# A change to a kernel

A Trainium2 kernel in Tile. Each change is traced through the code before it is run; then its result is given, and at the end why.

## The inputs

From the reference program:

~~~python
D_MODEL = 1024
BATCH = 1
SEQ = 256
DEPTH = 1
N_HEADS = 16
HEAD_DIM = 64
ATTN_WIDTH = N_HEADS * HEAD_DIM
KV_LATENT = 128
IDX_HEADS = 8
IDX_DIM = 64
TOPK_MAX = 256
Q_BLOCK = 128
RNN_WIDTH = 1024
RNN_BLOCKS = 16
RNN_BLOCK_DIM = RNN_WIDTH // RNN_BLOCKS
CONV_WIDTH = 4
LRU_C = 8.0
NORM_EPS = 1e-6
SPLITS = (ATTN_WIDTH, KV_LATENT, IDX_HEADS * IDX_DIM, IDX_DIM, IDX_HEADS, ATTN_WIDTH, RNN_WIDTH, RNN_WIDTH, 2 * D_MODEL)
IN_WIDTH = sum(SPLITS)
ROPE_THETA = 500000.0
MLA_HEADS = 8
MLA_NOPE = 64
MLA_ROPE = 32
MLA_V = 64
KV_LORA = 4 * MLA_V
Q_LORA = 3 * KV_LORA
ATTN_Q_BLOCK = 128
MOBA_HEADS = 8
MOBA_HD = 64
MOBA_ROT = MOBA_HD // 4
MOBA_BLOCK = 256
MOBA_TOPK = 3
MOBA_Q_CHUNK = 32
N_GROUPS = 4
EXPERTS_PER_GROUP = 8
N_EXPERTS = N_GROUPS * EXPERTS_PER_GROUP
EXPERT_TOPK = 2
EXPERT_FF = 256
EXPERT_BLOCK = 256
IN_WIDTH_2 = sum(IN_SPLITS)
_drawn_inputs = setup_inputs
def setup_inputs(seed=0):
    out = dict(first_inputs(seed))
    for name, value in second_inputs(seed + 1).items():
        if name != "x":
            out[name + "_2"] = value
    return out
def setup_inputs(seed=0):
    import zlib
    import numpy as np
    out = dict(_drawn_inputs(seed))
    spreads = {}
    factors = {'b_merge': 8.0,
     'kv_norm_gain': 8.0,
     'idx_ln_bias': 3.736,
     'conv_b': 2.815,
     'b_rg_a': 30.679,
     'b_rg_x': 8.0,
     'attn_norm_2': 7.525,
     'q_norm_2': 8.0,
     'kv_norm_2': 6.637,
     'b_router_group_2': 64.0,
     'final_norm_2': 21.599,
     'ffn_norm_2': 8.0,
     'b_router_expert_2': 21.76}
    for name, (base, spread) in spreads.items():
        noise = np.random.default_rng([zlib.crc32(name.encode()), seed]).standard_normal(out[name].shape)
        drawn = base * np.exp(spread * noise) if base else spread * noise
        out[name] = jnp.asarray(drawn.astype(out[name].dtype))
    for name, factor in factors.items():
        out[name] = (out[name] * factor).astype(out[name].dtype)
    return out
~~~

## The kernel

This version passes the check below. Parts that the changes do not touch are left out, as marked.

~~~python
from contextlib import ExitStack
import numpy as np
import concourse.bass as bass
import concourse.tile as tile
from concourse import mybir
from concourse._compat import with_exitstack
F32 = mybir.dt.float32
F32R = mybir.dt.float32r
I32 = mybir.dt.int32
AF = mybir.ActivationFunctionType
ALU = mybir.AluOpType
AX = mybir.AxisListType
PSUM = bass.MemoryType.PSUM
P = 128
T = 256
D = 1024
EPS = 1e-6
NEG = -1e30
TAKEN = -3e38
SLOT = 32
FILL = -2e38
NBIG, NMO, NS2, SPARE, POOLDIV = 19, 4, 7, 0, 3
KW = 5
SLOPES = [2.0 ** (-0.5 * (h + 1)) for h in range(16)]
PIECES = [("A", 1600), ("qi0", 2048), ("qi1", 2048), ("xr0", 2048), ("rg", 1024)]
# ... lines 26 to 32 left out
PIECES += [(f"{_n}{i}", 2048) for _n in ("qb", "kb", "vb") for i in range(2)]
PIECES += [(_n, 2048) for _n in ("g2a0", "g2a1", "oa0", "g2a2", "g2a3", "oa1")]
PIECES += [(f"g2b{i}", 2048) for i in range(4)] + [("ob0", 2048), ("ob1", 2048)]
PIECES += [(f"w2{i}", 2048) for i in range(4)]
DENSE = [n for n, _ in PIECES]
for _q in range(9):
    if _q < 8:
        PIECES += [(f"gu{_q}_{k}", 2048) for k in range(8)]
    if _q:
        PIECES += [(f"dn{_q - 1}_{h}", 2048) for h in range(4)]
QUARTERS = [(0, T), (T, T), (2 * T, T), (3 * T, T)]
LAST = [(0, T), (T, T), (2 * T, T), (3 * T, P), (3 * T + P, P)]
COLS = dict(PIECES)
OFFS = {}
_o = 0
for _n, _c in PIECES:
    OFFS[_n] = _o
    _o += P * _c
WTOTAL = _o
V_NORM, V_BM, V_CW, V_CB, V_BA, V_BX, V_FIN = 0, 8, 24, 56, 64, 72, 80
V_GF, V_GA2, V_QN, V_KN, V_FFN, V_HS = 88, 96, 104, 110, 112, 120
NV = 128
R_KV, R_LG, R_LB, R_RB = 0, 128, 192, 256
NR = 292
C_ID, C_TRI, C_IOTA = 0, 128, 256
NCA = 288
B_CM, B_DIST, B_RA, B_RB = 0, 256, 512, 640
NCB = 704
@with_exitstack
def tile_two_blocks(ctx: ExitStack, tc: tile.TileContext, w, xT_d, vecs_d, rows_d, consa_d, consb_d, wr_d, lam_d, out_d):
    nc = tc.nc
    cst = ctx.enter_context(tc.tile_pool(name="cst", bufs=1))
    s2p = ctx.enter_context(tc.tile_pool(name="s2p", bufs=NS2))
    tiny = ctx.enter_context(tc.tile_pool(name="tiny", bufs=4))
    bigp = ctx.enter_context(tc.tile_pool(name="bigp", bufs=NBIG))
    hl_stack, right_stack = ExitStack(), ExitStack()
    hlp = [hl_stack.enter_context(tc.tile_pool(name="hlp", bufs=4)), right_stack.enter_context(tc.tile_pool(name="hl2", bufs=2, side="right"))]
    dn = right_stack.enter_context(tc.tile_pool(name="dn", bufs=1, side="right"))
    psum_stack = ExitStack()
    psp = psum_stack.enter_context(tc.tile_pool(name="psp", bufs=2, space=PSUM))
    live = [0]
    def gone(n):
        live[0] -= n
    def big(name, dt=F32, cols=2048):
        live[0] += 1
        return slot(name, dt, cols)
    def slot(name, dt=F32, cols=2048):
        return bigp.tile([P, cols], dt, tag="big", name=name)
    def big3(name, dt=F32, m=8):
        return big(name, dt).rearrange("p (m t) -> p m t", m=m)
    def s2(name, dt=F32, cols=512):
        return s2p.tile([P, cols], dt, tag="s2", name=name)
    def tn(n, name, dt=F32):
        return tiny.tile([P, n], dt, tag=f"tn{n}", name=name)
    def mmp(name):
        return psp.tile([P, 512], F32, tag="mm", name=name, bufs=3)
    def pst(name):
        return psp.tile([P, 512], F32, tag="t", name=name)
    def pso(name="po"):
        return psp.tile([P, 512], F32, tag="o", name=name, bufs=1)
    raw = {}
    order = [n for n, _ in PIECES]
    emitted = [0]
    def load(n, t, c0=0, c1=None):
        c = COLS[n]
        c1 = c1 or c
        nc.sync.dma_start(t[:, c0:c1], w[OFFS[n]:OFFS[n] + P * c].rearrange("(p c) -> p c", p=P)[:, c0:c1])
    ring = []
    extra = []
    opened = []
    def more_slots(stack, name, n, side):
        stack.close()
        pool = ctx.enter_context(tc.tile_pool(name=name, bufs=n, side=side, reuse_waits="tile"))
        extra.extend([pool] * n)
        opened.extend([pool] * n)
    def alloc(name):
        i = emitted[0] - len(DENSE)
        if i < 0:
            return slot(name)
        if len(ring) < NBIG - 1 + NMO:
            ring.append(extra.pop() if extra else bigp)
        return ring[i % (NBIG - 1 + NMO)].tile([P, 2048], F32, tag="big", name=name)
    def ensure(upto):
        while emitted[0] <= upto:
            n = order[emitted[0]]
            raw[n] = alloc("w_" + n)
            if n in ("qi0", "dn7_3"):
                load(n, raw[n], 0, 1024)
                load(n, raw[n], 1024, 2048)
            else:
                load(n, raw[n])
            emitted[0] += 1
    def piece(name):
        i = order.index(name)
        ensure(max(i + 1, min(i - 1 + NBIG - live[0] - SPARE + len(opened), len(DENSE) - 1 + NBIG - 1 + len(opened))))
        return raw[name]
    xT = big3("xT")
    vecs = cst.tile([P, NV], F32, name="vecs")
    consa = cst.tile([P, NCA], F32, name="consa")
    consb = dn.tile([P, NCB], F32, name="consb")
    rows = cst.tile([P, NR], F32, name="rows")
    raw["A"] = slot("w_A")
    emitted[0] = 1
    for i in range(4):
        nc.sync.dma_start(xT[:, 2 * i:2 * i + 2, :], xT_d[:, 2 * i:2 * i + 2, :])
        if i == 0:
            nc.sync.dma_start(vecs, vecs_d)
        load("A", raw["A"], 400 * i, 400 * i + 400)
    ident = consa[:, C_ID:C_ID + P]
    tri = consa[:, C_TRI:C_TRI + P]
    iota = consa[:, C_IOTA:C_IOTA + 32]
    cm = consb[:, B_CM:B_CM + T]
    dist = consb[:, B_DIST:B_DIST + T]
    ones = cst.tile([P, P], F32, name="ones")
    nc.vector.memset(ones, 1.0)
    nc.scalar.activation(cst.tile([P, 1], F32, name="warm"), ones[:, 0:1], AF.Exp)
    pwarm = mmp("pwarm")
    for _ in range(5):
        nc.tensor.matmul(pwarm[:, 0:P], ones, vecs[:, 0:P], start=True, stop=True)
    ropeA = consb[:, B_RA:B_RA + 128].rearrange("p (b c) -> p b c", b=2)
    ropeB = consb[:, B_RB:B_RB + 64].rearrange("p (b c) -> p b c", b=2)
    def vec(base, m):
        return vecs[:, base + m:base + m + 1]
    def rsqrt(v, n, y=None):
        if y is None:
            y = tn(n, "rs_y")
        t = tn(n, "rs_t")
        vh = tn(n, "rs_v")
        nc.vector.tensor_scalar(y.bitcast(I32), v.bitcast(I32), -0.5, float(0x5F3759DF), ALU.mult, ALU.add)
        nc.vector.tensor_scalar(vh, v, -0.5, None, ALU.mult)
        for _ in range(3):
            for i in range(n):
                nc.vector.scalar_tensor_tensor(t[:, i:i + 1], y[:, i:i + 1], vh[:, i:i + 1], y[:, i:i + 1], ALU.mult, ALU.mult)
            nc.vector.scalar_tensor_tensor(y, t, 1.5, y, ALU.add, ALU.mult)
        return y
    todo = []
    def tick(n=1):
        for _ in range(n):
            if todo:
                for f in todo.pop(0):
                    f()
    nsplit = [0]
    def split(view, nk, width, eng=None):
        hl = (hlp[1] if len(hlp) > 1 and nsplit[0] % 3 == 0 else hlp[0]).tile([P, 1024], F32R, tag="hl", name="hl")
        n = nk * width
        h, l = (hl[:, o:o + n].rearrange("p (k c) -> p k c", k=nk) for o in (0, 512))
        nsplit[0] += 1
        e = eng or (nc.gpsimd if nsplit[0] % POOLDIV == 0 else nc.vector)
        nc.scalar.activation(h, view, AF.Copy)
        e.tensor_tensor(l, view, h.bitcast(F32), ALU.subtract)
        return h, l
    def mm3(out, ah, al, bh, bl, ks, first=True, last=True):
        n = 3 * len(ks)
        i = 0
        for k in ks:
            for l_, r_ in ((ah, bh), (ah, bl)):
                nc.tensor.matmul(out, l_(k), r_(k), start=first and i == 0, stop=last and i == n - 1)
                i += 1
        for k in ks:
            nc.tensor.matmul(out, al(k), bh(k), start=first and i == 0, stop=last and i == n - 1)
            i += 1
    def at(t, off=0):
        return lambda k: t[:, off + k, :]
    def dense_fm(ps, name, rh, rl, nk=8, width=T, c0=0, late=False):
        wv = piece(name)[:, :nk * width].rearrange("p (k c) -> p k c", k=nk)
        def part(j, q):
            c = c0 + j * P
            h, l = split(wv[:, 4 * q:4 * q + 4, c:c + P], 4, P)
            return ps[:, j * T:(j + 1) * T], (lambda k: h[:, k - 4 * q, :]), (lambda k: l[:, k - 4 * q, :]), rh, rl
        if late:
            for j in range(2):
                mm3(*part(j, 0), range(4), j == 0, False)
            tick()
            parts = [part(j, 1) for j in range(2)]
            for ks in ((4, 5), (6, 7)):
                for j in range(2):
                    mm3(*parts[j], ks, False, j == 1 and ks[0] == 6)
        else:
            nq = nk // 4
            for j in range(2):
                for q in range(nq):
                    mm3(*part(j, q), range(4 * q, 4 * q + 4), q == 0, q == nq - 1)
                if j == 0:
                    tick()
    def dense_tm(pss, name, ah, al, nk=8, width=T):
        wv = piece(name)[:, :nk * width].rearrange("p (k c) -> p k c", k=nk)
        n = min(512 // width, nk)
        one = pss[0] is pss[1]
        for q in range(0, nk, n):
            h, l = split(wv[:, q:q + n, :], n, width)
            for b in range(2):
                mm3(pss[b][:, (b * T if one else 0):][:, :width],
                    lambda k: ah[:, k, b * P:(b + 1) * P], lambda k: al[:, k, b * P:(b + 1) * P],
                    lambda k: h[:, k - q, :], lambda k: l[:, k - q, :], range(q, q + n),
                    q == 0 and (b == 0 or not one), q + n == nk and (b == 1 or not one))
            if q + n == nk // 2:
                tick()
    def bcast_s(col, tag, name):
        pt = pst("pb")
        dg = s2("dg")
        for b in range(2):
            nc.vector.tensor_scalar(dg[:, b * P:(b + 1) * P], ident, col[:, b:b + 1], None, ALU.mult)
            nc.tensor.matmul(pt[:, b * P:(b + 1) * P], ones, dg[:, b * P:(b + 1) * P], start=True, stop=True)
        t = dn.tile([P, T], F32, tag=tag, name=name)
        nc.vector.tensor_copy(t, pt[:, :T])
        return t
    def token_sums(groups):
        pt = pst("pts")
        for i, sqs in enumerate(groups):
            for b in range(2):
                for n, sq in enumerate(sqs):
                    nc.tensor.matmul(pt[:, 2 * i + b:2 * i + b + 1], sq[:, b * P:(b + 1) * P], ones[:, 0:1], start=n == 0, stop=n == len(sqs) - 1)
        return pt
    def bc2(t, m):
        return t.unsqueeze(1).to_broadcast([P, m, T])
    def v3(t, m=2):
        return t[:, :m * T].rearrange("p (m t) -> p m t", m=m)
    def split_out(dst_h, dst_l, src):
        nc.scalar.activation(dst_h, src, AF.Copy)
        nc.vector.tensor_tensor(dst_l, src, dst_h.bitcast(F32), ALU.subtract)
    BLK = ((0, P), (P, 3 * P))
    def attend(q_of, k_of, mask, scales, v_of, done):
        pr = []
        pT = []
        def logits():
            pss = [psp.tile([P, 512], F32, tag="s", name="ps_s") for _ in range(2)]
            for b, (c0, c1) in enumerate(BLK):
                for hd in range(2):
                    nc.tensor.matmul(pss[hd][:, c0:c1], q_of(hd, b), k_of(hd, c1 - c0), start=True, stop=True)
            for hd in range(2):
                ps = pss[hd]
                lg = s2("lg")
                mx = tn(2, "mx")
                sm = tn(2, "sm")
                for b, (c0, c1) in enumerate(BLK):
                    nc.vector.tensor_tensor_reduce(lg[:, c0:c1], ps[:, c0:c1], mask[b], -scales[hd], 3e38, ALU.add, ALU.min, mx[:, b:b + 1])
                    nc.scalar.activation(lg[:, c0:c1], lg[:, c0:c1], AF.Exp, bias=mx[:, b:b + 1], scale=-1.0, accum_out=sm[:, b:b + 1])
                nc.vector.reciprocal(sm, sm)
                for b, (c0, c1) in enumerate(BLK):
                    nc.vector.tensor_scalar(lg[:, c0:c1], lg[:, c0:c1], sm[:, b:b + 1], None, ALU.mult)
                pr.append(lg)
        def transposes():
            for hd in range(2):
                pt = pst("pt")
                for i in range(3):
                    nc.tensor.transpose(pt[:, i * P:(i + 1) * P], pr[hd][:, i * P:(i + 1) * P], ident)
                t = s2("pT")
                nc.scalar.activation(t[:, :3 * P], pt[:, :3 * P], AF.Copy)
                pT.append(t)
        def values():
            po = pso()
            for hd in range(2):
                o = po[64 * hd:64 * hd + 64, :]
                nc.tensor.matmul(o[:, 0:T], v_of(hd, 0), pT[hd][:, 0:T], start=True, stop=False)
                nc.tensor.matmul(o[:, P:T], v_of(hd, 1), pT[hd][:, T:3 * P], start=False, stop=True)
            done(po)
        return logits, transposes, values
    def pairs(units):
        st = [[units[0][0]]]
        for m, u in enumerate(units):
            st += [[units[m + 1][0]] if m + 1 < len(units) else [], [u[1]], [u[2]]]
        return [x for x in st if x]
    xh = big3("xh", F32R)
    xl = big3("xl", F32R)
    sqf = big("sqf")
    wA = raw["A"][:, :1600].rearrange("p (k c) -> p k c", k=8)
    pA = [psp.tile([P, 512], F32, tag="s", name="pA") for _ in range(2)]
    for q in range(4):
        for k in range(2 * q, 2 * q + 2):
            nc.scalar.activation(xh[:, k, :], xT[:, k, :], AF.Copy, scale=vec(V_NORM, k))
            nc.vector.scalar_tensor_tensor(xl[:, k, :], xT[:, k, :], vec(V_NORM, k), xh[:, k, :].bitcast(F32), ALU.mult, ALU.subtract)
        h, l = split(wA[:, 2 * q:2 * q + 2, :], 2, 200, nc.vector)
        for b in range(2):
            mm3(pA[b][:, 0:200],
                lambda k: xh[:, 2 * q + k, b * P:(b + 1) * P], lambda k: xl[:, 2 * q + k, b * P:(b + 1) * P],
                lambda k: h[:, k, :], lambda k: l[:, k, :], range(2), q == 0, q == 3)
        x2k = xT[:, 2 * q:2 * q + 2, :]
        sqk = sqf[:, 512 * q:512 * q + 512]
        if q < 3:
            nc.gpsimd.tensor_tensor(v3(sqk), x2k, x2k, ALU.mult)
        else:
            nc.scalar.activation(v3(sqk), x2k, AF.Square)
        if q:
            nc.gpsimd.tensor_tensor(sqf[:, 0:512], sqf[:, 0:512], sqk, ALU.add)
    ensure(1)
    nc.sync.dma_start(consa, consa_d)
    ensure(2)
    nc.sync.dma_start(rows, rows_d.partition_broadcast(P))
    ensure(3)
    nc.sync.dma_start(consb, consb_d)
    xhk, xlk = at(xh), at(xl)
    misc = big("misc")
    qi = misc[:, 0:1024].rearrange("p (m t) -> p m t", m=4)
    ctok = misc[:, 1024:1280].rearrange("p (b c) -> p b c", b=2)
    kdup = misc[:, 1280:1536].rearrange("p (b c) -> p b c", b=2)
    cT = misc[:, 1536:1792]
    kT = misc[:, 1792:2048]
    s_tok = cst.tile([P, 2], F32, name="s_tok")
    w8 = cst.tile([P, 16], F32, name="w8")
    def input_scale():
        pt = token_sums([[sqf[:, 0:T], sqf[:, T:2 * T]]])
        v = tn(2, "v")
        nc.vector.tensor_scalar(v, pt[:, 0:2], 1.0 / D, EPS, ALU.mult, ALU.add)
        rsqrt(v, 2, s_tok)
        gone(1)
    def latent_and_key():
        zt = s2("zt")
        for b in range(2):
            nc.vector.tensor_scalar(zt[:, b * T:b * T + 200], pA[b][:, 0:200], s_tok[:, b:b + 1], None, ALU.mult)
        va = tn(4, "va")
        junk = s2("junk")
        st6 = tn(12, "st6")
        mv = tn(4, "mv")
        for b in range(2):
            nc.vector.scalar_tensor_tensor(junk[:, :P], zt[:, b * T:b * T + P], 1.0 / KV, zt[:, b * T:b * T + P], ALU.mult, ALU.mult, accum_out=va[:, b:b + 1])
            nc.vector.bn_stats(st6[:, 6 * b:6 * b + 6], zt[:, b * T + P:b * T + 192])
            nc.vector.bn_aggr(mv[:, 2 * b:2 * b + 2], st6[:, 6 * b:6 * b + 6])
        nc.vector.tensor_copy(va[:, 2:4], mv.rearrange("p (b s) -> p b s", s=2)[:, :, 1])
        nc.vector.tensor_scalar(va, va, EPS, None, ALU.add)
        ra = rsqrt(va, 4)
        for b in range(2):
            nc.vector.tensor_scalar(kdup[:, b, 0:64], zt[:, b * T + P:b * T + 192], mv[:, 2 * b:2 * b + 1], ra[:, 2 + b:3 + b], ALU.subtract, ALU.mult)
            nc.vector.tensor_tensor(kdup[:, b, 0:64], kdup[:, b, 0:64], rows[:, R_LG:R_LG + 64], ALU.mult)
            nc.vector.tensor_tensor(kdup[:, b, 0:64], kdup[:, b, 0:64], rows[:, R_LB:R_LB + 64], ALU.add)
            nc.vector.tensor_copy(kdup[:, b, 64:128], kdup[:, b, 0:64])
            nc.vector.tensor_scalar(w8[:, 8 * b:8 * b + 8], zt[:, b * T + 192:b * T + 200], 8.0 ** -0.5, None, ALU.mult)
            nc.vector.scalar_tensor_tensor(ctok[:, b, :], zt[:, b * T:b * T + P], ra[:, b:b + 1], rows[:, R_KV:R_KV + P], ALU.mult, ALU.mult)
    def ck_transpose():
        ptA = pst("ptA")
        for b in range(2):
            nc.tensor.transpose(ptA[:, b * P:(b + 1) * P], kdup[:, b, :], ident)
        for b in range(2):
            nc.tensor.transpose(ptA[:, T + b * P:T + (b + 1) * P], ctok[:, b, :], ident)
        nc.vector.tensor_copy(kT, ptA[:, 0:T])
        nc.vector.tensor_copy(cT, ptA[:, T:2 * T])
    input_scale()
    latent_and_key()
    for i in range(2):
        ps = mmp("p_qi")
        dense_fm(ps, f"qi{i}", xhk, xlk)
        if i == 0:
            s_bc = bcast_s(s_tok, "u1f", "s_bc")
        nc.vector.tensor_tensor(qi[:, 2 * i:2 * i + 2, :], v3(ps), bc2(s_bc, 2), ALU.mult)
    sc = s2("sc")
    def index_scores(m):
        pss = [psp.tile([P, 512], F32, tag="s", name="ps_i") for _ in range(2)]
        for b, (c0, c1) in enumerate(BLK):
            for hd in range(2):
                r0 = 64 * hd
                nc.tensor.matmul(pss[hd][:, c0:c1], qi[r0:r0 + 64, m, b * P:(b + 1) * P], kT[r0:r0 + 64, 0:c1 - c0], start=True, stop=True, tile_position=(r0, 0))
        for hd in range(2):
            j = 2 * m + hd
            rl = s2("rl")
            nc.scalar.activation(rl[:, :3 * P], pss[hd][:, :3 * P], AF.Relu, scale=0.125)
            for b, (c0, c1) in enumerate(BLK):
                prev = (cm[:, P:T] if b == 0 else cm) if j == 0 else sc[:, c0:c1]
                nc.vector.scalar_tensor_tensor(sc[:, c0:c1], rl[:, c0:c1], w8[:, 8 * b + j:8 * b + j + 1], prev, ALU.mult, ALU.add)
    dm = dn.tile([P, 512], F32, tag="u2", name="dm")
    wk = s2("wk")
    def pick(r):
        for b, (c0, c1) in enumerate(BLK):
            src = sc if r == 0 else wk
            m8 = tn(8, "m8")
            nc.vector.max(m8, src[:, c0:c1])
            nc.vector.match_replace(wk[:, c0:c1], m8, src[:, c0:c1], TAKEN)
        if r == 7:
            nc.vector.tensor_scalar(wk[:, :3 * P], wk[:, :3 * P], -2e30, NEG, ALU.is_gt, ALU.mult)
            nc.vector.tensor_tensor(dm[:, 0:P], wk[:, 0:P], dist[:, P:T], ALU.add)
            nc.vector.tensor_tensor(dm[:, P:3 * P], wk[:, P:3 * P], dist, ALU.add)
    kv = {}
    def head_k(i):
        if i == 0:
            kv["k"] = big3("kTs")
        uu = raw["ukuv"]
        ps = pst("p_uk")
        for j in range(2):
            m = 2 * i + j
            nc.tensor.matmul(ps[:, j * T:(j + 1) * T], uu[:, m * P:(m + 1) * P], cT, start=True, stop=True)
        for j in range(2):
            m = 2 * i + j
            nc.scalar.activation(kv["k"][:, m, :], ps[:, j * T:(j + 1) * T], AF.Copy, scale=vec(V_HS, m))
    def head_v(i):
        if i == 0:
            kv["v"] = big3("vv", m=2)
        uu = raw["ukuv"]
        for b in range(2):
            ps = pst("p_uv")
            nc.tensor.matmul(ps, cT[:, b * P:(b + 1) * P], uu[:, 1024 + 512 * i:1536 + 512 * i], start=True, stop=True)
            nc.scalar.activation(kv["v"][:, b, 512 * i:512 * i + 512], ps, AF.Copy)
        gone(2 * i)
    hb = cst.tile([P, 32], F32, name="hb")
    sp4 = cst.tile([P, 8], F32, name="sp4")
    nsp4 = cst.tile([P, 8], F32, name="nsp4")
    nc.vector.tensor_scalar(hb[:, 0:16], vecs[:, V_BM:V_BM + 16], 0.5, None, ALU.mult)
    nc.vector.tensor_scalar(hb[:, 16:32], vecs[:, V_BA:V_BA + 16], 0.5, None, ALU.mult)
    lam = cst.tile([P, 8], F32, name="lam")
    nc.sync.dma_start(lam, lam_d)
    ab = tn(8, "ab")
    nlam = tn(8, "nlam")
    nc.vector.tensor_scalar(nlam, lam, -1.0, None, ALU.mult)
    nc.vector.tensor_tensor(ab, lam, nlam, ALU.min)
    nc.scalar.activation(ab, ab, AF.Exp)
    nc.scalar.activation(ab, ab, AF.Ln, bias=1.0)
    nc.vector.scalar_tensor_tensor(sp4, nlam, 0.0, ab, ALU.max, ALU.add)
    nc.vector.tensor_scalar(nsp4, sp4, -4.0, None, ALU.mult)
    nc.vector.tensor_scalar(sp4, sp4, 4.0, None, ALU.mult)
    gfa = cst.tile([P, 8], F32, name="gfa")
    nc.vector.tensor_tensor(gfa, vecs[:, V_GF:V_GF + 8], vecs[:, V_GA2:V_GA2 + 8], ALU.mult)
    live[0] += 2
    wr = cst.tile([P, 8, 36], F32, name="wr")
    nc.sync.dma_start(wr, wr_d)
    nc.gpsimd.tensor_tensor(wr, wr, vecs[:, V_FFN:V_FFN + 8].unsqueeze(2).to_broadcast([P, 8, 36]), ALU.mult)
    rgv = raw["rg"][:, :1024].rearrange("p (m g j) -> p m g j", m=8, g=2)
    la = big3("la")
    yy = big("yy")
    yy3 = yy.rearrange("p (m t) -> p m t", m=8)
    ix = big3("ix")
    xrt = {}
    xcs = {}
    def rnn_conv(m):
        xr = xrt[m // 2][:, m % 2, :]
        xc = xcs[m] = s2("xc")
        nc.scalar.activation(xc[:, :T], xr[:, 3:259], AF.Identity, bias=vec(V_CB, m), scale=vec(V_CW, 3 * 8 + m))
        for kk in range(3):
            nc.vector.scalar_tensor_tensor(xc[:, :T], xr[:, kk:kk + T], vec(V_CW, kk * 8 + m), xc[:, :T], ALU.mult, ALU.add)
    def rnn_gate(m):
        xc = xcs[m]
        pg = pst("pg")
        for g in range(2):
            for r0 in (0, 64):
                r = slice(r0, r0 + 64)
                nc.tensor.matmul(pg[r, g * T:(g + 1) * T], rgv[r, m, g, :], xc[r, :T], start=True, stop=True)
        rt = s2("rt")
        for g in range(2):
            nc.scalar.activation(rt[:, g * T:(g + 1) * T], pg[:, g * T:(g + 1) * T], AF.Tanh, bias=hb[:, 16 + 8 * g + m:17 + 8 * g + m], scale=0.5)
        tt = s2("tt")
        nc.scalar.activation(la[:, m, :], rt[:, 0:T], AF.Exp, bias=nsp4[:, m:m + 1], scale=nsp4[:, m:m + 1])
        nc.scalar.activation(tt[:, 0:T], rt[:, 0:T], AF.Tanh, bias=sp4[:, m:m + 1], scale=sp4[:, m:m + 1])
        nc.vector.tensor_scalar(tt[:, T:2 * T], tt[:, 0:T], 1.0, None, ALU.add)
        nc.vector.reciprocal(tt[:, T:2 * T], tt[:, T:2 * T])
        nc.vector.scalar_tensor_tensor(yy3[:, m, :], tt[:, 0:T], 2.0, tt[:, T:2 * T], ALU.mult, ALU.mult)
        nc.vector.scalar_tensor_tensor(ix[:, m, :], rt[:, T:2 * T], 1.0, xc[:, :T], ALU.add, ALU.mult)
        gone(m // 7)
    def rnn_scan(m):
        if m == 0:
            nc.scalar.activation(yy, yy, AF.Sqrt, scale=1.0 / 16)
        nc.gpsimd.tensor_tensor(yy3[:, m, :], yy3[:, m, :], ix[:, m, :], ALU.mult)
        nc.vector.tensor_tensor_scan(ix[:, m, :], la[:, m, :], yy3[:, m, :], 0.0, ALU.mult, ALU.add)
        gone(2 * (m // 7))
    def L(f, *a):
        return lambda: f(*a)
    todo += [[], [], [], [ck_transpose], [], [L(index_scores, 0)], [L(index_scores, 1)], [L(index_scores, 2)], [L(index_scores, 3), L(rnn_conv, 0)]]
    for m in range(8):
        st = [[L(pick, m)], [L(rnn_gate, m)]]
        if m < 7:
            st[0].append(L(rnn_conv, m + 1))
        if m < 4:
            st[1].append(L(head_k, m))
        elif m < 6:
            st[1].append(L(head_v, m - 4))
        todo += st
    for i in range(4):
        ps = mmp("p_xr")
        dense_fm(ps, f"xr{i}", xhk, xlk)
        xr = s2("xr", cols=520).rearrange("p (m t) -> p m t", m=2)
        nc.gpsimd.memset(xr[:, :, 0:3], 0.0)
        nc.vector.tensor_tensor(xr[:, :, 3:259], v3(ps), bc2(s_bc, 2), ALU.mult)
        xrt[i] = xr
        tick()
    qT = big3("qT")
    for i in range(4):
        ps = mmp("p_q")
        dense_fm(ps, f"q{i}", xhk, xlk)
        nc.vector.tensor_tensor(qT[:, 2 * i:2 * i + 2, :], v3(ps), bc2(s_bc, 2), ALU.mult)
        tick()
    att = {}
    def attn1(m):
        def done(po):
            if m == 0:
                att["o"] = big3("oT")
            nc.scalar.activation(att["o"][:, m, :], po[:, :T], AF.Copy, scale=0.5)
            gone(3 * (m // 7))
        return attend(lambda hd, b: qT[64 * hd:64 * hd + 64, m, b * P:(b + 1) * P],
                      lambda hd, n: kv["k"][64 * hd:64 * hd + 64, m, 0:n],
                      (dm[:, 0:P], dm[:, P:3 * P]), SLOPES[2 * m:2 * m + 2],
                      lambda hd, b: kv["v"][:, b, 64 * (2 * m + hd):64 * (2 * m + hd) + 64], done)
    st = pairs([attn1(m) for m in range(8)])
    for m in range(8):
        st[m].append(L(rnn_scan, m))
    todo += st
    def merge_gate(nm, base, i, dst):
        ps = mmp("p_" + nm)
        dense_fm(ps, f"{nm}{i}", xhk, xlk)
        g = s2("g")
        nc.vector.tensor_tensor(v3(g), v3(ps), bc2(s_bc, 2), ALU.mult)
        for j in range(2):
            m = 2 * i + j
            nc.scalar.activation(dst[:, m, :], g[:, j * T:(j + 1) * T], AF.Tanh, bias=hb[:, base + m:base + m + 1], scale=0.5)
        tick()
    def gated(nm, i, other, dh, dl):
        ps = mmp("p_" + nm)
        dense_fm(ps, f"{nm}{i}", xhk, xlk)
        sl = slice(2 * i, 2 * i + 2)
        g = s2("g")
        t = s2("gt")
        nc.vector.tensor_tensor(v3(g), v3(ps), bc2(s_bc, 2), ALU.mult)
        nc.scalar.activation(t, g, AF.Tanh, scale=0.5)
        nc.gpsimd.tensor_tensor(v3(g), v3(g), other()[:, sl, :], ALU.mult)
        nc.vector.scalar_tensor_tensor(t, t, 1.0, g, ALU.add, ALU.mult)
        split_out(dh[:, sl, :], dl[:, sl, :], v3(t))
        tick()
# ... lines 544 to 582 left out
    sq1 = dn.tile([P, 512], F32, tag="u2", name="sq1")
    for i in range(4):
# ... lines 585 to 592 left out
        for j in range(2):
            m = 2 * i + j
            q = s2("q") if m else sq1
            nc.scalar.activation(q[:, 0:T], xT[:, m, :], AF.Square)
            nc.scalar.activation(q[:, T:2 * T], xT[:, m, :], AF.Square, scale=vec(V_GF, m))
# ... lines 598 to 600 left out
    s1 = cst.tile([P, 2], F32, name="s1")
    s12 = cst.tile([P, 2], F32, name="s12")
    sbc = {}
    def block2_scale():
        pt = token_sums([[sq1[:, 0:T]], [sq1[:, T:2 * T]]])
        v = tn(2, "v")
        nc.vector.tensor_scalar(v, pt[:, 0:2], 1.0 / D, EPS, ALU.mult, ALU.add)
        rsqrt(v, 2, s1)
        v2 = tn(2, "v2")
        nc.vector.tensor_tensor(v2, s1, s1, ALU.mult)
        nc.vector.scalar_tensor_tensor(v2, v2, 1.0 / D, pt[:, 2:4], ALU.mult, ALU.mult)
        nc.vector.tensor_scalar(v2, v2, EPS, None, ALU.add)
        nc.vector.tensor_tensor(s12, rsqrt(v2, 2), s1, ALU.mult)
    def block2_bcast():
        sbc["12"] = bcast_s(s12, "u1f", "s12_bc")
        sbc["1"] = bcast_s(s1, "u1e", "s1_bc")
# ... lines 617 to 619 left out
    sq2 = dn.tile([P, 2, T], F32, tag="u2", name="sq2")
    for i in range(4):
        ps = mmp("p_cq")
        dense_fm(ps, f"cq{i}" if i < 3 else "ckv", hhk, hlk, late=i == 0)
        if i == 1:
            block2_scale()
# ... lines 626 to 633 left out
        if i in (0, 3):
            nc.gpsimd.tensor_tensor(sq2[:, i // 3, :], q[:, 0:T], q[:, T:2 * T], ALU.add)
        else:
            for j in range(2):
                nc.gpsimd.tensor_tensor(sq2[:, 0, :], sq2[:, 0, :], q[:, j * T:(j + 1) * T], ALU.add)
# ... lines 639 to 641 left out
    def put_o(which, m, po):
        if m == 0:
            obo[which] = big3("o" + which, F32R)
        split_out(obo[which][:, m, :], obo[which][:, 4 + m, :], po[:, :T])
        gone((3 if which == "a" else 2) * (m // 3))
    def rope_tm(X, H, rot, tab, eng=None):
        eng = eng or nc.vector
        half = rot // 2
        t = s2("rope")[:, :H * rot].rearrange("p (h r) -> p h r", h=H)
        bc = lambda a, n: a.unsqueeze(1).to_broadcast([P, H, n])
        eng.tensor_tensor(t[:, :, 0:half], X[:, :, half:rot], bc(tab[:, rot:rot + half], half), ALU.mult)
        eng.tensor_tensor(t[:, :, half:rot], X[:, :, 0:half], bc(tab[:, rot + half:2 * rot], half), ALU.mult)
        eng.tensor_tensor(X, X, bc(tab[:, 0:rot], rot), ALU.mult)
        eng.tensor_tensor(X, X, t, ALU.add)
    krt = dn.tile([P, 2, 32], F32, name="krt")
    sqk = cst.tile([P, 4], F32, name="sqk")
# ... lines 658 to 660 left out
    krf = dn.tile([32, T], F32, tag="u1g", name="krf")
    nc.scalar.activation(krf, ps[0:32, 0:T], AF.Copy)
    def key_rope():
        pt = pst("ptk")
        for b in range(2):
            nc.tensor.transpose(pt[:, 32 * b:32 * b + 32], krf[:, b * P:(b + 1) * P], ident[0:32, 0:32])
        for b in range(2):
            nc.vector.tensor_scalar(krt[:, b, :], pt[:, 32 * b:32 * b + 32], s12[:, b:b + 1], None, ALU.mult)
            rope_tm(krt[:, b, :].unsqueeze(1), 1, 32, ropeA[:, b, :])
    def latent_scales():
        s12q = tn(2, "s12q")
        nc.vector.tensor_tensor(s12q, s12, s12, ALU.mult)
        pt = token_sums([[sq2[:, 0, :]], [sq2[:, 1, :]]])
        vq = tn(4, "vq")
        for i, dim in ((0, 768), (1, 256)):
            nc.vector.scalar_tensor_tensor(vq[:, 2 * i:2 * i + 2], s12q, 1.0 / dim, pt[:, 2 * i:2 * i + 2], ALU.mult, ALU.mult)
        nc.vector.tensor_scalar(vq, vq, EPS, None, ALU.add)
        rq = rsqrt(vq, 4)
        for i in range(2):
            nc.vector.tensor_tensor(sqk[:, 2 * i:2 * i + 2], rq[:, 2 * i:2 * i + 2], s12, ALU.mult)
# ... lines 681 to 706 left out
    def mla_rope(b):
        rope_tm(qtm[:, b, :].rearrange("p (h c) -> p h c", c=96)[:, :, 64:96], 8, 32, ropeA[:, b, :])
        nc.gpsimd.tensor_copy(ktm[:, b, :, 64:96], krt[:, b, :].unsqueeze(1).to_broadcast([P, 8, 32]))
    mla = {}
    def mla_T(i):
        if i == 0:
            mla["q"] = big3("qTm")
            mla["k"] = big3("kTm")
        for src, dst in ((qtm, mla["q"]), (ktm.rearrange("p b h c -> p b (h c)"), mla["k"])):
            pt = pst("ptm")
            for j in range(2):
                for b in range(2):
                    c = (2 * i + j) * 96
                    nc.tensor.transpose(pt[0:96, j * T + b * P:j * T + (b + 1) * P], src[:, b, c:c + 96], ident)
            nc.vector.tensor_copy(dst[0:96, 2 * i:2 * i + 2, :], v3(pt)[0:96])
        gone(2 * (i // 3))
    def attn_mla(m):
        return attend(lambda hd, b: mla["q"][0:96, 2 * m + hd, b * P:(b + 1) * P],
                      lambda hd, n: mla["k"][0:96, 2 * m + hd, 0:n],
                      cmask, [96.0 ** -0.5] * 2,
                      lambda hd, b: vm[:, b, 64 * (2 * m + hd):64 * (2 * m + hd) + 64],
                      lambda po: put_o("a", m, po))
    mla_rope(0)
# ... lines 730 to 737 left out
    for i in range(6):
        ps = mmp("p_qkv")
        dense_tm((ps, ps), f"{'qkv'[i // 2]}b{i % 2}", hh, hl_)
        for b in range(2):
            dst = qkt[:, b, i * T:(i + 1) * T] if i < 4 else vb[:, b, (i - 4) * T:(i - 3) * T]
            nc.scalar.activation(dst, ps[:, b * T:(b + 1) * T], AF.Copy, scale=s12[:, b:b + 1])
        tick()
    tok = {}
    def residual(i, b):
        if i == 0 and b == 0:
            tok["x2"] = big3("x2", m=2)
        if b == 0:
            for j in range(4):
                m = 4 * i + j
                nc.vector.scalar_tensor_tensor(xT[:, m, :], xT[:, m, :], vec(V_GF, m), sbc["1"], ALU.mult, ALU.mult)
        pt = pst("ptx")
        for j in range(4):
            nc.tensor.transpose(pt[:, j * P:(j + 1) * P], xT[:, 4 * i + j, b * P:(b + 1) * P], ident)
        nc.scalar.activation(tok["x2"][:, b, 512 * i:512 * i + 512], pt, AF.Copy)
        gone(i * b)
    def moba_rope(b):
        rope_tm(qkt[:, b, :].rearrange("p (h c) -> p h c", c=64)[:, :, 0:16], 16, 16, ropeB[:, b, :])
    def moba_T(i):
        if i == 0:
            kv["m"] = big3("qkT")
        pt = pst("ptq")
        for j in range(2):
            for b in range(2):
                c = (2 * i + j) * P
                nc.tensor.transpose(pt[:, j * T + b * P:j * T + (b + 1) * P], qkt[:, b, c:c + P], ident)
        nc.vector.tensor_copy(kv["m"][:, 2 * i:2 * i + 2, :], v3(pt))
        gone(i // 3)
    def attn_moba(m):
        return attend(lambda hd, b: kv["m"][64 * hd:64 * hd + 64, m, b * P:(b + 1) * P],
                      lambda hd, n: kv["m"][64 * hd:64 * hd + 64, 4 + m, 0:n],
                      cmask, [64.0 ** -0.5] * 2,
                      lambda hd, b: vb[:, b, 64 * (2 * m + hd):64 * (2 * m + hd) + 64],
                      lambda po: put_o("b", m, po))
    moba_rope(0)
# ... lines 777 to 780 left out
    def gate2(nm, i, dst):
        ps = mmp("p_" + nm)
        dense_fm(ps, f"{nm}{i}", hhk, hlk)
        g = s2("g")
        nc.vector.tensor_tensor(v3(g), v3(ps), bc2(sbc["12"], 2), ALU.mult)
        nc.scalar.activation(dst[:, 2 * i:2 * i + 2, :], v3(g), AF.Tanh, scale=0.5)
        tick()
    def out2(which, i, j):
        ps = mmp("p_o" + which)
        o = obo[which]
        dense_fm(ps, f"o{which}{i}", at(o), at(o, 4), 4, 512, T * j)
        return ps, slice(4 * i + 2 * j, 4 * i + 2 * j + 2)
# ... lines 793 to 811 left out
    for i in range(2):
        for j in range(2):
            ps, m = out2("b", i, j)
            mt = s2("mt")
            nc.vector.scalar_tensor_tensor(v3(mt), tgb[:, m, :], 1.0, v3(ps), ALU.add, ALU.mult)
            (nc.vector if i * j else nc.gpsimd).tensor_tensor(v3(mt), v3(mt), tga[:, m, :], ALU.add)
            split_out(m2h[:, m, :], m2l[:, m, :], v3(mt))
    gone(3)
    def rtile(n, name, dt=F32):
        return cst.tile([P, 2, n], dt, name="r_" + name)
# ... lines 822 to 827 left out
    trir = cst.tile([P, 2, P], F32R, name="trir")
    nc.gpsimd.tensor_copy(trir[:, 0, :], tri)
    nc.gpsimd.tensor_copy(trir[:, 1, :], ones)
    ssx = cst.tile([P, 2, 4], F32, name="ssx")
    s3 = cst.tile([P, 2], F32, name="s3")
    def keep_warm(pool, t):
        tag, n = ("mm", t.shape[-1]) if pool is psp else ("m", T)
        pt = pool.tile([P, 512], F32, tag=tag, name="pwarm", bufs=3)
        nc.tensor.matmul(pt[:, 0:T], ones, t if n == T else t.unsqueeze(1).to_broadcast([P, T // n, n]), start=True, stop=True)
    plg = [pso("plg"), psp.tile([P, 512], F32, tag="s", name="plg")]
    vpre = tn(2, "vpre")
    for i in range(4):
        last = i == 3
        pss = [mmp("p_w2"), psp.tile([P, 512], F32, tag="s", name="p_w2")] if last else [mmp("p_w2")] * 2
        dense_tm(pss, f"w2{i}", m2h, m2l)
        for b in range(2):
            xs = x2[:, b, i * T:(i + 1) * T]
            nc.vector.scalar_tensor_tensor(xs, pss[b][:, (0 if last else b * T):][:, :T], 0.5, xs, ALU.mult, ALU.add)
            j2 = s2("j2")
            nc.scalar.activation(j2[:, :T], xs, AF.Square, accum_out=ssx[:, b, i:i + 1])
# ... lines 848 to 856 left out
            if last:
                vx = tn(1, "vx")
                nc.vector.scalar_tensor_tensor(vx, ssx[:, b, 3:4], 1.0 / D, vpre[:, b:b + 1], ALU.mult, ALU.add)
                keep_warm(psp, x2[:, b, i * T:(i + 1) * T])
# ... lines 861 to 888 left out
    pp = pst("p_pos")
    nc.tensor.matmul(pp[:, 0:32], trir[:, 0, :], Aa[:, 0, :], start=True, stop=True)
    nc.tensor.matmul(pp[:, 32:64], trir[:, 1, :], Aa[:, 0, :], start=True, stop=False)
    nc.tensor.matmul(pp[:, 32:64], trir[:, 0, :], Aa[:, 1, :], start=False, stop=True)
    pc = pst("p_cnt")
    nc.tensor.matmul(pc[:, 0:32], trir[:, 1, :], Aa[:, 0, :], start=True, stop=False)
    nc.tensor.matmul(pc[:, 0:32], trir[:, 1, :], Aa[:, 1, :], start=False, stop=True)
    far = rtile(32, "far")
    nc.vector.tensor_scalar(far, ex[:, :, 0:32], TAKEN, 4096.0, ALU.not_equal, ALU.mult)
# ... lines 898 to 915 left out
    nri = cst.tile([P, 1], I32, name="nri")
    def rounds():
        cmx = tn(1, "cmx")
        nc.vector.tensor_reduce(cmx, pc[:, 0:32], AX.X, ALU.max)
        thr = tn(8, "thr")
        nc.vector.tensor_scalar(thr[:, 0:7], iota[:, 1:8], float(SLOT), cmx, ALU.mult, ALU.is_lt)
        nrf = tn(1, "nrf")
        nc.vector.tensor_reduce(nrf, thr[:, 0:7], AX.X, ALU.add)
        nc.vector.tensor_copy(nri, nrf)
    gain2 = [vecs[:, V_FFN + 2 * i:V_FFN + 2 * i + 2].unsqueeze(2).to_broadcast([P, 2, P]) for i in range(4)]
    def one_hot(name, q):
        G = s2(name, cols=256).rearrange("p (b e s) -> p b e s", b=2, e=4)
        for b in range(2):
            sh = [P, 4, SLOT]
            nc.vector.tensor_tensor(G[:, b], pos[:, b, 4 * q:4 * q + 4].unsqueeze(2).to_broadcast(sh), iota.unsqueeze(1).to_broadcast(sh), ALU.is_equal)
        return G
    def gather(q, psm):
        G = one_hot("G", q).rearrange("p b e s -> p b (e s)")
        xg = [s2("xe").rearrange("p (k s) -> p k s", k=4) for _ in range(2)]
        def part(i):
            px = psm.tile([P, 512], F32, tag="m", name="px", bufs=3)
            for j in range(2):
                for b in range(2):
                    k = 2 * i + j
                    nc.tensor.matmul(px[:, j * P:(j + 1) * P], x2[:, b, k * P:(k + 1) * P], G[:, b], start=b == 0, stop=b == 1)
            nc.vector.tensor_tensor(xg[i // 2][:, i % 2 * 2:i % 2 * 2 + 2, :], px[:, :T].rearrange("p (k s) -> p k s", k=2), gain2[i], ALU.mult)
        def scales():
            pn = psm.tile([P, 512], F32, tag="m", name="pn", bufs=3)
            for b in range(2):
                nc.tensor.matmul(pn[:, 0:1], G[:, b], s3[:, b:b + 1], start=b == 0, stop=b == 1)
            ss = tn(2, "ss")
            nc.vector.tensor_scalar(ss[:, 0:1], pn[:, 0:1], 0.5, None, ALU.mult)
            nc.vector.tensor_tensor(ss[:, 1:2], ss[:, 0:1], ss[:, 0:1], ALU.mult)
            return ss
        return part, scales, xg
    def spread(q, psm, Ww):
        GW = one_hot("GW", q)
        for b in range(2):
            nc.vector.tensor_tensor(GW[:, b], GW[:, b], Ww[:, b, 4 * q:4 * q + 4].unsqueeze(2).to_broadcast([P, 4, SLOT]), ALU.mult)
        pw = psm.tile([P, 512], F32, tag="m", name="pw", bufs=3)
        for b in range(2):
            nc.tensor.transpose(pw[:, b * P:(b + 1) * P], GW[:, b].rearrange("p e s -> p (e s)"), ident)
        gwT = s2("gwT")
        nc.scalar.activation(gwT[:, :T], pw[:, :T], AF.Copy, scale=2.0)
        return gwT
    def products(q, get, psm, part, scales, xg, fresh):
        pgu = psm.tile([P, 512], F32, tag="g", name="pgu", bufs=1)
        ss = None if fresh else scales()
        for k in range(8):
            if fresh and k % 2 == 0:
                part(k // 2)
            wgu = get(f"gu{q}_{k}")
            for j in range(4):
                nc.tensor.matmul(pgu[32 * j:32 * j + 32, :], xg[k // 4][:, k % 4, 32 * j:32 * j + 32], wgu[:, 512 * j:512 * j + 512], start=k == 0, stop=k == 7, tile_position=(0, 32 * j))
            if q == 7 and k >= KW and not fresh:
                keep_warm(psm, wgu[:, 0:T])
# ... lines 972 to 977 left out
    def hidden(psm, th):
        ph = psm.tile([P, 512], F32, tag="m", name="ph", bufs=3)
        for i in range(2):
            nc.tensor.transpose(ph[:, i * P:(i + 1) * P], th[:, i * P:(i + 1) * P], ident)
        hT_ = s2("hT_")
        nc.vector.tensor_copy(hT_[:, :T], ph[:, :T])
        return hT_
    def outputs(q, get, psm, hT_, gwT, add):
        def down(c, n):
            py = psm.tile([P, 512], F32, tag="m", name="py", bufs=3)
            wd = get(f"dn{q}_{c // T}")
            o = 8 * (c % T)
            for kf in range(2):
                for j in range(4):
                    nc.tensor.matmul(py[32 * j:32 * j + 32, 0:n], hT_[:, kf * P + 32 * j:kf * P + 32 * j + 32], wd[:, o:o + n], start=kf == 0, stop=kf == 1, tile_position=(0, 32 * j))
                    o += n
            ys = s2("ys")
            nc.vector.tensor_copy(ys[:, :n], py[:, :n])
            return ys
        def sums(c, n, ys):
            for b in range(2):
                add(b, c, n, gwT[:, b * P:(b + 1) * P], ys[:, :n])
        cols = LAST if q == 7 else QUARTERS
        ys = []
        for i, (c, n) in enumerate(cols):
# ... lines 1003 to 1009 left out
    def store(xg, ssf):
        vp = tn(2, "vp")
        sf = tn(2, "sf")
        nc.vector.tensor_reduce(vp, ssf[:, :, 0:4], AX.X, ALU.add)
        nc.vector.tensor_scalar(vp, vp, 1.0 / D, EPS, ALU.mult, ALU.add)
        for b in range(2):
            vf = tn(1, "vf")
            nc.vector.scalar_tensor_tensor(vf, ssf[:, b, 4:5], 1.0 / D, vp[:, b:b + 1], ALU.mult, ALU.add)
            rsqrt(vf, 1, sf[:, b:b + 1])
        for b in range(2):
            for i in range(2):
                sl = slice(512 * i, 512 * i + 512)
                if i:
                    nc.scalar.activation(xg[:, b, sl], xg[:, b, sl], AF.Copy, scale=sf[:, b:b + 1])
                else:
                    nc.vector.tensor_scalar(xg[:, b, sl], xg[:, b, sl], sf[:, b:b + 1], None, ALU.mult)
                (nc.scalar if i else nc.sync).dma_start(out_d[b * P:(b + 1) * P, sl], xg[:, b, sl])
    def add_to(pool, xo, b, c, n, lhsT, rhs):
        pa = pool.tile([P, 512], F32, tag="m", name="pa", bufs=3)
        nc.tensor.matmul(pa[:, :n], lhsT, rhs, start=True, stop=True)
        sl = slice(c, c + n)
        nc.vector.tensor_tensor(xo[:, b, sl], xo[:, b, sl], pa[:, :n], ALU.add)
    def finish(xo, xg, fin, ssf, b, c, n):
        sl = slice(c, c + n)
        j2 = s2("j2")
        i = [c for c, _ in LAST].index(c)
        if i == 4 and b:
            nc.vector.scalar_tensor_tensor(j2[:, :n], xo[:, b, sl], 1.0, xo[:, b, sl], ALU.mult, ALU.mult, accum_out=ssf[:, b, i:i + 1])
        else:
            nc.scalar.activation(j2[:, :n], xo[:, b, sl], AF.Square, accum_out=ssf[:, b, i:i + 1])
        nc.gpsimd.tensor_tensor(xg[:, b, sl], xo[:, b, sl], fin[:, sl], ALU.mult)
    def final_gain(psm):
        fin = big("fin")[:, 0:D]
        for i in range(2):
            dg = s2("dgf")
            pf = psm.tile([P, 512], F32, tag="m", name="pf", bufs=3)
            for j in range(4):
                sl = slice(j * P, (j + 1) * P)
                nc.vector.tensor_scalar(dg[:, sl], ident, vec(V_FIN, 4 * i + j), None, ALU.mult)
            nc.tensor.matmul(pf, ones, dg[:, 0:512], start=True, stop=True)
            nc.scalar.activation(fin[:, 512 * i:512 * i + 512], pf, AF.Copy)
        return fin
    ssf = cst.tile([P, 2, 5], F32, name="ssf")
    psum_stack.close()
    with tc.tile_pool(name="psm", bufs=1, space=PSUM) as psm:
        acc = []
        def add(q):
            def f(b, c, n, lhsT, rhs):
                nc.tensor.matmul(acc[0][:, b, c // 512, c % 512:c % 512 + n], lhsT, rhs, start=q == 0 and c % 512 == 0, stop=q == 6 and c % 512 == T)
            return f
        def add_last(b, c, n, lhsT, rhs):
            add_to(psm, xo, b, c, n, lhsT, rhs)
            finish(xo, xg, fin, ssf, b, c, n)
        def get(n):
            return raw[n]
        th = products(0, get, psm, *gather(0, psm), True)
        Ww = weights()
        rounds()
        gwT = spread(0, psm, Ww)
        acc.append(psm.tile([P, 2, 2, 512], F32, tag="acc", name="acc", bufs=1))
# ... lines 1070 to 1093 left out
    with tc.For_i(0, nrv, 1):
        with tc.tile_pool(name="psl", bufs=1, space=PSUM) as psl:
            nc.vector.tensor_scalar(pos, pos, -float(SLOT), None, ALU.add)
            for q in range(8):
                def get_again(n):
                    if n not in again:
                        again[n] = big("l_" + n)
                        load(n, again[n])
                    return again[n]
                def add_again(b, c, n, lhsT, rhs):
                    add_to(psl, xo, b, c, n, lhsT, rhs)
                    if q == 7:
                        finish(xo, xg, fin, ssf, b, c, n)
                again = {}
                th = products(q, get_again, psl, *gather(q, psl), True)
                outputs(q, get_again, psl, hidden(psl, th), spread(q, psl, Ww), add_again)
            store(xg, ssf)
KV = 128
def _kcols(a, k):
    return a.reshape(k, P, a.shape[1]).transpose(1, 0, 2)
# ... lines 1114 to 1133 left out
def _pack(i):
# ... lines 1135 to 1139 left out
    def blocks(name, a, n, width=T):
        for j in range(n):
            out[f"{name}{j}"] = a[:, :, j * width:(j + 1) * width]
    blocks("qi", win[:, :, 1152:1664], 2)
    blocks("xr", win[:, :, 2760:3784], 4)
    blocks("q", win[:, :, 0:1024], 4)
# ... lines 1146 to 1172 left out
    for q in range(8):
# ... lines 1174 to 1177 left out
        for h in range(4):
            s = 2 if q == 7 and h == 3 else 1
            a = wd[4 * q:4 * q + 4, :, h * T:(h + 1) * T].reshape(4, 2, P, s, T // s)
            out[f"dn{q}_{h}"] = a.transpose(2, 3, 1, 0, 4)
# ... lines 1182 to 1185 left out
    def put(base, a):
        a = a.reshape(-1, P).T
        vecs[:, base:base + a.shape[1]] = a
# ... lines 1189 to 1209 left out
def kernel(**inputs):
# ... lines 1211 to 1216 left out
    for name, a in _pack(inputs):
        a = np.ascontiguousarray(a)
        arrays[f"in_{name}_dram"] = a
        args.append(nc.dram_tensor(f"in_{name}_dram", a.shape, _mybir.dt.from_np(a.dtype), kind="ExternalInput").ap())
    args.append(nc.dram_tensor("out_0_dram", (T, D), _mybir.dt.float32, kind="ExternalOutput").ap())
    with _tile.TileContext(nc, schedule_with_timeline_sim=True) as tc:
        tile_two_blocks(tc, *args)
    r = _run(nc, [arrays], core_ids=[0])
    return r.results[0]["out_0_dram"].reshape(1, T, D)
~~~

## The check

Each version is built for the chip and then run in the instruction-level simulator with its race detector on. The run must end, and the outputs must be finite and agree with the reference within bounds. A version can fail by a data race, a semaphore race, a deadlock, NaN or inf, wrong values, a read of memory that it has not written, or a refusal by the build. The simulator fills memory that was never written with NaN and refuses most reads of bytes that still belong to an earlier tile. Tile gives a tile its slot at its first write; tiles of one tag take their slots in the order in which the code first writes them, while other ready work may be reordered; a deadlock over slots is found when the kernel is built. The race detector takes semaphore waits and drains, with what follows from them, as order. Queue order serves between TensorE's matmuls and transposes, except in the row-tile case below; on another engine it does not order a compute instruction's write after an earlier compute instruction's read, whatever the distance. It also counts as data races, when nothing orders them, two engines on one PSUM bank and 32-partition quadrant, reads included; two matmuls from different row tiles of one tiling mode into one bank and quadrant; and two Pool instructions in which different Q7 cores both read or both write the same 16 partitions, the cores being counted from each operand's start partition. A wait on an engine's compute instruction covers its earlier compute instructions. Most reads of SBUF or PSUM bytes last written under another tensor's name are refused, padding included.

## Change 1, to the kernel above

~~~diff
--- before.py
+++ after.py
@@ -160,10 +160,16 @@
         vh = tn(n, "rs_v")
         nc.vector.tensor_scalar(y.bitcast(I32), v.bitcast(I32), -0.5, float(0x5F3759DF), ALU.mult, ALU.add)
         nc.vector.tensor_scalar(vh, v, -0.5, None, ALU.mult)
-        for _ in range(3):
+        y3 = tn(n, "rs_y3")
+        nc.vector.tensor_scalar(y3, y, 1.5, None, ALU.mult)
+        for step in range(2):
             for i in range(n):
                 nc.vector.scalar_tensor_tensor(t[:, i:i + 1], y[:, i:i + 1], vh[:, i:i + 1], y[:, i:i + 1], ALU.mult, ALU.mult)
-            nc.vector.scalar_tensor_tensor(y, t, 1.5, y, ALU.add, ALU.mult)
+            if step == 0:
+                nc.vector.scalar_tensor_tensor(t, t, 5.0 / 3.0, t, ALU.add, ALU.mult)
+                nc.vector.scalar_tensor_tensor(y, t, 1.25, y3, ALU.add, ALU.mult)
+            else:
+                nc.vector.scalar_tensor_tensor(y, t, 1.5, y, ALU.add, ALU.mult)
         return y
     todo = []
     def tick(n=1):
@@ -379,7 +385,7 @@
         for b, (c0, c1) in enumerate(BLK):
             for hd in range(2):
                 r0 = 64 * hd
-                nc.tensor.matmul(pss[hd][:, c0:c1], qi[r0:r0 + 64, m, b * P:(b + 1) * P], kT[r0:r0 + 64, 0:c1 - c0], start=True, stop=True, tile_position=(r0, 0))
+                nc.tensor.matmul(pss[hd][:, c0:c1], qi[r0:r0 + 64, m, b * P:(b + 1) * P], kT[r0:r0 + 64, 0:c1 - c0], start=True, stop=True)
         for hd in range(2):
             j = 2 * m + hd
             rl = s2("rl")
~~~

### Trace

1. The diff, in order.
 - `rsqrt`: a new tile `y3 = tn(n, "rs_y3")` with tag `tn{n}`, written by `tensor_scalar(y3, y, 1.5, ...)`. The loop of three Newton steps becomes two steps, the first with a quadratic in `t`: `t = (t + 5/3) * t`, then `y = (t + 1.25) * y3`.
 - `index_scores`: `tile_position=(r0, 0)` is dropped from the matmul into `pss[hd]`, tag `s`, operands at rows `r0` = 0 or 64.

2. Arithmetic. With `vh = -0.5 v`, the loop gives t = -0.5·v·y². The third-order step is y·(15/8 − 10/8·vy² + 3/8·v²y⁴). With vy² = −2t this is y·(15/8 + 5/2·t + 3/2·t²) = 1.5y·(t² + 5/3·t + 5/4). The code computes exactly this, since `y3` is 1.5·y taken before `y` changes. The magic-number guess is off by about 3.5 percent, so the cubic step leaves about 2.5·e³ ≈ 1e-4 and the Newton step about 1.5·e² ≈ 2e-8. Precision holds.

3. Operands and ordering. `y3`, `t` and `y` are fp32 SBUF tiles on VectorE with immediates. `t` is output and both inputs of one instruction, over the same elements, so each element is read before its own write. Column writes `t[:, i:i+1]` cover all n columns before the whole `t` is read. `y3` is fully written by its own `tensor_scalar`. Tile tracks these RAW and WAR edges on tiles and emits the waits. No race arises here.

4. Slots. `tiny` has `bufs=4`, and `tn` uses `tag=f"tn{n}"`, so all tiles of one width share four slots. First writes inside `rsqrt` now come in the order `y` (if not passed), `vh`, `y3`, `t`. Is there a call where more than four are live?

5. `input_scale`, n = 2, `y` is `s_tok` from `cst`: tag `tn2` holds `v`, `vh`, `y3`, `t`, four in all. It fits, and `v` is free after `vh` is written anyway.

6. `latent_and_key`, n = 4, `ra = rsqrt(va, 4)` with `y` not passed. Tag `tn4` in order of first write:
 - `va`: slot 1, by `scalar_tensor_tensor(... accum_out=va[:, b:b + 1])`.
 - `mv`: slot 2, by `bn_aggr(mv[:, 2 * b:2 * b + 2], ...)`.
 - `rs_y`: slot 3.
 - `rs_v`: slot 4; this is also the last read of `va`, so slot 1 comes free.
 - `rs_y3`: slot 1.
 - `rs_t`: needs a fifth live slot.
 `st6` is `tn12`, so it is not counted.

7. Can any of the four holders go before `t` is written?
 - `mv` is still read by `tensor_scalar(kdup[:, b, 0:64], zt[...], mv[:, 2 * b:2 * b + 1], ra[:, 2 + b:3 + b], ...)`, which needs the finished `ra`, hence `t`.
 - `rs_y` is `ra` itself, read there and by the `ctok` instruction.
 - `rs_v` is read by the `t` instructions of both steps.
 - `rs_y3` is last read by `tensor_scalar`'s successor `y = (t + 1.25) * y3`, which needs `t`.
 Every release waits on the first write of `t`, and that write waits on a release. That is a cycle over slots.

8. The same count on the earlier code: `va`, `mv`, `rs_y`, `rs_v` fill four, then `rs_t` takes the slot of `va`. It fits exactly, which agrees with the version that passes. Reordering does not help: first writes of one tag keep code order, and the five tiles `mv`, `rs_y`, `rs_v`, `rs_y3`, `rs_t` must coexist under any order.

9. Other calls. `block2_scale`'s second call: `v2` is dead after `vh`, leaving `y`, `vh`, `y3`, `t`: four; the earlier `v` is already dead. `latent_scales`: `vq` is dead after `vh`, again four, with `s12q` in `tn2`. `store`: n = 1, `y` is a slice of `sf` in `tn2`, so `vf`, `vh`, `y3`, `t` fit in `tn1`. Only step 6 overflows among the printed calls.

10. `tile_position`. The Trainium skill's tensor-engine page says the tile position must match the operands' start partitions, row from the SBUF start and column from the PSUM start. Here these are rows 0 or 64 and output partition 0, so the dropped value was what the operands already imply. `attend` issues matmuls on `64 * hd` rows without the argument. The two row tiles write different `pss[hd]` tiles, so different banks. This hunk closes.

11. The arithmetic and the matmul hunk hold, but `latent_and_key` needs five live `tn4` tiles in four slots on every schedule. The forecast is a deadlock over slots, found when the kernel is built, before any value is computed.

Verdict before the run: it deadlocks (chance of passing: 3 in 100).

### Result

The version deadlocked.

~~~text
DeadlockException: Deadlock detected!
Tile rs_t_241 (needed by I-247, InstTensorScalarPtr from kernel.py::167) is waiting for a slot of tag 'tn4' of pool 'tiny' (bufs=4); all of that tag's slots are held by mv_231, rs_v_242, rs_y3_245, rs_y_240.
If the tiles on a line above must be live at the same time, raise bufs= for their tag or give some of them another tag.
  line 1228, in kernel: with _tile.TileContext(nc, schedule_with_timeline_sim=True) as tc:
~~~

## Trying a fix

Steps 6 and 7 found this. `rs_t_241` wants a `tn4` slot while `mv_231`, `rs_v_242`, `rs_y3_245` and `rs_y_240` hold all four. The new `y3` tile set it off. Scaling `y` in place needs no fifth slot and no SBUF beyond the four.

~~~diff
--- before.py
+++ after.py
@@ -161,6 +161,4 @@
         nc.vector.tensor_scalar(y.bitcast(I32), v.bitcast(I32), -0.5, float(0x5F3759DF), ALU.mult, ALU.add)
         nc.vector.tensor_scalar(vh, v, -0.5, None, ALU.mult)
-        y3 = tn(n, "rs_y3")
-        nc.vector.tensor_scalar(y3, y, 1.5, None, ALU.mult)
         for step in range(2):
             for i in range(n):
@@ -168,5 +166,6 @@
             if step == 0:
                 nc.vector.scalar_tensor_tensor(t, t, 5.0 / 3.0, t, ALU.add, ALU.mult)
-                nc.vector.scalar_tensor_tensor(y, t, 1.25, y3, ALU.add, ALU.mult)
+                nc.vector.tensor_scalar(y, y, 1.5, None, ALU.mult)
+                nc.vector.scalar_tensor_tensor(y, t, 1.25, y, ALU.add, ALU.mult)
             else:
                 nc.vector.scalar_tensor_tensor(y, t, 1.5, y, ALU.add, ALU.mult)
~~~

The demand on every `tn` tag returns to that of the passing kernel, so `rs_t` takes the slot `va` leaves. `y` is scaled only after the columns of `t` have read it, so the cubic step keeps its value, and Tile orders the in-place writes. No space is added. What remains is rounding that might move a near-tie in a selection, and the implied tile position, which `attend` already relies on for rows starting at 64. Chance of passing: 92 in 100.

The patched version passed the check.

The run confirms that four `tn4` slots suffice once `rs_y3` is gone; the patched version was not run on a chip. The patch cures the fault for the check. The cubic step and the instruction count stay, but the 1.5 product must now come after the reads of `y` by the column writes of `t`, so the freedom to place it before them is given up. A tag of its own for `rs_y3` would keep that freedom, for more SBUF. No run tested the `tile_position` hunk alone.

## Why change 1 failed

The rule comes from the code and the message: `tiny` is opened with `bufs=4`, and `tn` uses `tag=f"tn{n}"`, so all tiles of one width share four slots, the caller's tiles and the helper's alike. Before the change `rs_t` took the slot of `va`, and nothing was spare for a further tile of that width while `mv` and `ra` were still to be read.

On a chip. The build stops while the instructions are being ordered, so no program exists and nothing reaches a chip.

The trace in hindsight. The forecast was right. Steps 6 and 7 decided it, and step 8's count for the code before the change, four slots with `rs_t` reusing that of `va`, also holds: the patched version returns to that count and passes.

Step 9 covers printed calls only; any callers of `rsqrt` in the left-out lines were not counted, as its words "among the printed calls" say. The patched version keeps the two-step arithmetic and the matmul without `tile_position=(r0, 0)`, so the doubts closed in steps 2 and 10 also passed the simulator, which settles nothing about the chip for step 10.

To carry over. When a shared helper gains a temporary in a tag common to its callers, count for every caller the tiles of that tag still live at each first write, including the caller's own tiles read after the helper returns, against `bufs`.
